# Staging tiles for the hi/lo weight blobs of the second output-projection half, at the start of the feed-forward section

A Trainium2 kernel in Tile, reviewed for correctness before it was run.

## The reference

~~~python
import jax, jax.numpy as jnp
from jax import lax
import numpy as np
D_MODEL = 2048
BATCH = 1
SEQ = 512
DEPTH = 1
D_MIX = D_MODEL
D_CONV = D_MIX // 2
CONV_WIDTH = 3
N_HEADS = 8
HEAD_DIM = 128
D_ATTN = N_HEADS * HEAD_DIM
N_KV_HEADS = 2
GQA_GROUP = N_HEADS // N_KV_HEADS
D_KV = N_KV_HEADS * HEAD_DIM
N_BRANCH = 3
CMP_LEN = 32
CMP_STRIDE = 16
CMP_HIDDEN = 256
SLC_LEN = 64
N_SLC = 16
WINDOW = 512
Q_BLOCK = 128
ROPE_THETA = 10000.0
D_FF = 4 * D_MODEL
EPS = 1e-6
FORCE_BONUS = 1e4
D_IN = 3 * D_CONV + D_ATTN + 2 * N_BRANCH * D_KV + N_BRANCH * N_HEADS
kernel_name = "hybrid_shortconv_nsa_adaln_block"
def rms_norm(x, g):
    xf = x.astype(jnp.float32)
    y = xf * lax.rsqrt(jnp.mean(xf * xf, axis=-1, keepdims=True) + EPS)
    return (y * g.astype(jnp.float32)).astype(x.dtype)
def modulate(h, shift, scale):
    return h * (1 + scale[:, None, :]) + shift[:, None, :]
def rope_tables(seq):
    inv = ROPE_THETA ** (-jnp.arange(0, HEAD_DIM, 2, dtype=jnp.float32) / HEAD_DIM)
    ang = jnp.arange(seq, dtype=jnp.float32)[:, None] * inv[None, :]
    return jnp.cos(ang), jnp.sin(ang)
def apply_rope(x, cos, sin):
    xf = x.astype(jnp.float32)
    x1, x2 = jnp.split(xf, 2, axis=-1)
    c = cos[:, None, :]
    s = sin[:, None, :]
    return jnp.concatenate([x1 * c - x2 * s, x2 * c + x1 * s], axis=-1).astype(x.dtype)
def masked_softmax(s, mask):
    s = jnp.where(mask, s, jnp.finfo(jnp.float32).min)
    p = jax.nn.softmax(s, axis=-1)
    return jnp.where(mask, p, 0.0)
def split_points():
    sizes = [D_CONV, D_CONV, D_CONV, D_ATTN] + [D_KV] * (2 * N_BRANCH) + [N_BRANCH * N_HEADS]
    return [int(v) for v in np.cumsum(sizes)[:-1]]
def short_conv_mixer(u_b, u_c, u_h, conv_w, conv_b):
    v = u_c * u_h
    S = v.shape[1]
    vp = jnp.pad(v, ((0, 0), (CONV_WIDTH - 1, 0), (0, 0)))
    z = conv_b + sum(conv_w[k] * vp[:, k:k + S] for k in range(CONV_WIDTH))
    return u_b * z
def compress(kv, pe, w1, w2):
    S = kv.shape[2]
    n_cmp = (S - CMP_LEN) // CMP_STRIDE + 1
    idx = jnp.arange(n_cmp)[:, None] * CMP_STRIDE + jnp.arange(CMP_LEN)[None, :]
    blocks = kv[:, :, idx, :] + pe
    flat = blocks.reshape(blocks.shape[:3] + (CMP_LEN * HEAD_DIM,))
    return jax.nn.gelu(flat @ w1) @ w2
def nsa_attention(q, k_cmp, v_cmp, k_slc, v_slc, k_win, v_win, gates):
    B, _, S, _ = q.shape
    n_cmp = k_cmp.shape[2]
    n_slc = S // SLC_LEN
    top = min(N_SLC, n_slc)
    n_qb = S // Q_BLOCK
    scale = HEAD_DIM ** -0.5
    cmp_end = jnp.arange(n_cmp) * CMP_STRIDE + CMP_LEN - 1
    ci = jnp.arange(n_cmp)[:, None]
    sj = jnp.arange(n_slc)[None, :]
    cmp_to_slc = ((ci * CMP_STRIDE <= sj * SLC_LEN + SLC_LEN - 1)
                  & (ci * CMP_STRIDE + CMP_LEN - 1 >= sj * SLC_LEN)).astype(jnp.float32)
    k_blocks = k_slc.reshape(B, N_KV_HEADS, n_slc, SLC_LEN, HEAD_DIM)
    v_blocks = v_slc.reshape(B, N_KV_HEADS, n_slc, SLC_LEN, HEAD_DIM)
    pad = ((0, 0), (0, 0), (WINDOW, 0), (0, 0))
    k_wp = jnp.pad(k_win, pad)
    v_wp = jnp.pad(v_win, pad)
    bi = jnp.arange(B)[:, None, None, None]
    gi = jnp.arange(N_KV_HEADS)[None, :, None, None]
    blk_ids = jnp.arange(n_slc)[None, :]
    in_blk = jnp.arange(SLC_LEN)
    def one_block(qb):
        qs = qb * Q_BLOCK
        t = qs + jnp.arange(Q_BLOCK)
        qbk = lax.dynamic_slice_in_dim(q, qs, Q_BLOCK, axis=2).reshape(
            B, N_KV_HEADS, GQA_GROUP, Q_BLOCK, HEAD_DIM)
        s = jnp.einsum('bgrqd,bgnd->bgrqn', qbk, k_cmp).astype(jnp.float32) * scale
        p_cmp = masked_softmax(s, cmp_end[None, :] <= t[:, None])
        o_cmp = jnp.einsum('bgrqn,bgnd->bgrqd', p_cmp.astype(v_cmp.dtype), v_cmp)
        imp = jnp.einsum('bgrqn,nj->bgqj', p_cmp, cmp_to_slc)
        cur = (t // SLC_LEN)[:, None]
        valid = blk_ids * SLC_LEN <= t[:, None]
        forced = (blk_ids == 0) | (blk_ids == cur) | (blk_ids == cur - 1)
        score = jnp.where(valid, imp + jnp.where(forced, FORCE_BONUS, 0.0), -1.0)
        _, sel = lax.top_k(score, top)
        k_sel = k_blocks[bi, gi, sel].reshape(B, N_KV_HEADS, Q_BLOCK, top * SLC_LEN, HEAD_DIM)
        v_sel = v_blocks[bi, gi, sel].reshape(B, N_KV_HEADS, Q_BLOCK, top * SLC_LEN, HEAD_DIM)
        pos = (sel[..., None] * SLC_LEN + in_blk).reshape(B, N_KV_HEADS, Q_BLOCK, top * SLC_LEN)
        s = jnp.einsum('bgrqd,bgqkd->bgrqk', qbk, k_sel).astype(jnp.float32) * scale
        p = masked_softmax(s, (pos <= t[:, None])[:, :, None])
        o_slc = jnp.einsum('bgrqk,bgqkd->bgrqd', p.astype(v_sel.dtype), v_sel)
        kw = lax.dynamic_slice_in_dim(k_wp, qs, WINDOW + Q_BLOCK, axis=2)
        vw = lax.dynamic_slice_in_dim(v_wp, qs, WINDOW + Q_BLOCK, axis=2)
        kpos = (qs - WINDOW + jnp.arange(WINDOW + Q_BLOCK))[None, :]
        wmask = (kpos >= 0) & (kpos <= t[:, None]) & (kpos > t[:, None] - WINDOW)
        s = jnp.einsum('bgrqd,bgkd->bgrqk', qbk, kw).astype(jnp.float32) * scale
        p = masked_softmax(s, wmask)
        o_win = jnp.einsum('bgrqk,bgkd->bgrqd', p.astype(vw.dtype), vw)
        g = lax.dynamic_slice_in_dim(gates, qs, Q_BLOCK, axis=1).reshape(
            B, Q_BLOCK, N_KV_HEADS, GQA_GROUP, N_BRANCH).transpose(0, 2, 3, 1, 4)
        return g[..., 0:1] * o_cmp + g[..., 1:2] * o_slc + g[..., 2:3] * o_win
    out = lax.map(one_block, jnp.arange(n_qb))
    return out.transpose(1, 0, 4, 2, 3, 5).reshape(B, S, D_ATTN)
def setup_inputs(seed: int = 0) -> dict:
    key = jax.random.key(seed)
    ks = jax.random.split(key, 24)
    f32 = jnp.float32
    def nrm(k, shape, s):
        return jax.random.normal(k, shape, f32) * s
    L = DEPTH
    return {
        "x": nrm(ks[0], (BATCH, SEQ, D_MODEL), 1.0),
        "c": nrm(ks[1], (BATCH, D_MODEL), 1.0),
        "w_ada": nrm(ks[2], (L, D_MODEL, 6 * D_MODEL), 0.5 * D_MODEL ** -0.5),
        "b_ada": nrm(ks[3], (L, 6 * D_MODEL), 0.02),
        "norm1_g": 1.0 + nrm(ks[4], (L, D_MODEL), 0.02),
        "w_in": nrm(ks[5], (L, D_MODEL, D_IN), D_MODEL ** -0.5),
        "conv_w": nrm(ks[6], (L, CONV_WIDTH, D_CONV), CONV_WIDTH ** -0.5),
        "conv_b": nrm(ks[7], (L, D_CONV), 0.02),
        "cmp_pe_k": nrm(ks[8], (L, CMP_LEN, HEAD_DIM), 0.1),
        "cmp_pe_v": nrm(ks[9], (L, CMP_LEN, HEAD_DIM), 0.1),
        "cmp_w1_k": nrm(ks[10], (L, CMP_LEN * HEAD_DIM, CMP_HIDDEN), (CMP_LEN * HEAD_DIM) ** -0.5),
        "cmp_w2_k": nrm(ks[11], (L, CMP_HIDDEN, HEAD_DIM), CMP_HIDDEN ** -0.5),
        "cmp_w1_v": nrm(ks[12], (L, CMP_LEN * HEAD_DIM, CMP_HIDDEN), (CMP_LEN * HEAD_DIM) ** -0.5),
        "cmp_w2_v": nrm(ks[13], (L, CMP_HIDDEN, HEAD_DIM), CMP_HIDDEN ** -0.5),
        "gnorm_conv_g": 1.0 + nrm(ks[14], (L, D_CONV), 0.02),
        "gnorm_attn_g": 1.0 + nrm(ks[15], (L, D_ATTN), 0.02),
        "w_out": nrm(ks[16], (L, D_MIX, D_MODEL), D_MIX ** -0.5),
        "norm2_g": 1.0 + nrm(ks[17], (L, D_MODEL), 0.02),
        "w_ff1": nrm(ks[18], (L, D_MODEL, D_FF), D_MODEL ** -0.5),
        "w_ff2": nrm(ks[19], (L, D_FF, D_MODEL), D_FF ** -0.5),
        "normf_g": 1.0 + nrm(ks[20], (D_MODEL,), 0.02),
    }
def reference(x, c, w_ada, b_ada, norm1_g, w_in, conv_w, conv_b, cmp_pe_k, cmp_pe_v,
              cmp_w1_k, cmp_w2_k, cmp_w1_v, cmp_w2_v, gnorm_conv_g, gnorm_attn_g,
              w_out, norm2_g, w_ff1, w_ff2, normf_g):
    B, S, _ = x.shape
    cos, sin = rope_tables(S)
    mod_all = jnp.einsum('bd,ldm->lbm', jax.nn.silu(c), w_ada) + b_ada[:, None, :]
    cuts = split_points()
    def kv_heads(t, rope):
        t = t.reshape(B, S, N_KV_HEADS, HEAD_DIM)
        if rope:
            t = apply_rope(t, cos, sin)
        return t.transpose(0, 2, 1, 3)
    for l in range(DEPTH):
        sh1, sc1, g1, sh2, sc2, g2 = jnp.split(mod_all[l], 6, axis=-1)
        h = modulate(rms_norm(x, norm1_g[l]), sh1, sc1)
        u = h @ w_in[l]
        u_b, u_c, u_h, q, kc, vc, ksl, vsl, kwn, vwn, gl = jnp.split(u, cuts, axis=-1)
        y_conv = short_conv_mixer(u_b, u_c, u_h, conv_w[l], conv_b[l])
        q = apply_rope(q.reshape(B, S, N_HEADS, HEAD_DIM), cos, sin).transpose(0, 2, 1, 3)
        k_cmp = compress(kv_heads(kc, True), cmp_pe_k[l], cmp_w1_k[l], cmp_w2_k[l])
        v_cmp = compress(kv_heads(vc, False), cmp_pe_v[l], cmp_w1_v[l], cmp_w2_v[l])
        gates = jax.nn.sigmoid(gl.astype(jnp.float32)).astype(x.dtype).reshape(
            B, S, N_HEADS, N_BRANCH)
        y_attn = nsa_attention(q, k_cmp, v_cmp, kv_heads(ksl, True), kv_heads(vsl, False),
                               kv_heads(kwn, True), kv_heads(vwn, False), gates)
        mixed = jnp.concatenate([rms_norm(y_conv, gnorm_conv_g[l]),
                                 rms_norm(y_attn, gnorm_attn_g[l])], axis=-1)
        x = x + g1[:, None, :] * (mixed @ w_out[l])
        h = modulate(rms_norm(x, norm2_g[l]), sh2, sc2)
        x = x + g2[:, None, :] * (jnp.square(jax.nn.relu(h @ w_ff1[l])) @ w_ff2[l])
    return rms_norm(x, normf_g)
_drawn_inputs = setup_inputs
def setup_inputs(seed=0):
    import zlib
    import numpy as np
    out = dict(_drawn_inputs(seed))
    spreads = {}
    factors = {'norm1_g': 7.133,
     'conv_b': 191.53,
     'cmp_pe_k': 8.0,
     'cmp_pe_v': 13.234,
     'gnorm_conv_g': 112.316,
     'gnorm_attn_g': 109.901,
     'norm2_g': 18.091,
     'normf_g': 24.011}
    for name, (base, spread) in spreads.items():
        noise = np.random.default_rng([zlib.crc32(name.encode()), seed]).standard_normal(out[name].shape)
        drawn = base * np.exp(spread * noise) if base else spread * noise
        out[name] = __import__('jax').numpy.asarray(drawn.astype(out[name].dtype))
    for name, factor in factors.items():
        out[name] = (out[name] * factor).astype(out[name].dtype)
    return out
~~~

## The kernel before

This version passed the check below.

Parts that the change does not touch are left out, as marked.

~~~python
import math
from itertools import cycle
from contextlib import ExitStack
import concourse.bass as bass
import concourse.tile as tile
from concourse import mybir
from concourse._compat import with_exitstack
F32 = mybir.dt.float32
F32R = mybir.dt.float32r
BF16 = mybir.dt.bfloat16
AF = mybir.ActivationFunctionType
OP = mybir.AluOpType
AX = mybir.AxisListType
P = 128
T = 512
D = 2048
NK = D // P
HD = 128
NG = 2
NR = 4
NQ = T // P
NCMP = (T - 32) // 16 + 1
EPS = 1e-6
NEG = -1e30
BIG = 3e38
SCALE = HD ** -0.5
BLOB = 1088
SLOT = 1024
WIDE = 1088
SHIFT = 16
VEC_W = 336 + 88
CST_W = 1281 - 1152 + 80
NMAIN = 29
NSIDE = 7
NWA = 8
NBANK = 6
NCV = 7
NU = 4
SLACK = 1.0
SOON = 10.0
STAND = 10.0
LATER = 1.3
BURST = 1.0
SPARE = 2.0
TABLE = 1.28
ROOM = 1.0
EARLIER = 30.0
V_BADA, V_N1, V_CW, V_CB, V_GC, V_GA, V_N2, V_NF, V_C, V_ID, V_END = \
    0, 96, 112, 136, 144, 152, 160, 176, 192, 208, 336
C_COS, C_SIN, C_MASK, C_CMASK, C_ROW, C_END = 0, 512, 1024, 1152, 1280, 1281
M_SH1, M_SC1, M_G1, M_SH2, M_SC2, M_G2 = range(6)
class Order:
    RATE, RUSH = 340e3, 410e3
# ... lines 54 to 133 left out
    def record(self, eng, op, real, args, kw):
# ... lines 135 to 148 left out
        for ap in outs + ins:
# ... lines 150 to 152 left out
            if name not in self.seen:
                self.seen[name] = []
                self.past[name] = []
                if ap.space != bass.MemoryType.DRAM and ap.tensor.tag == self.tag and name in read:
                    self.outer.add(name)
                elif ap.space != bass.MemoryType.DRAM and name not in read and name not in self.outer:
                    tag, bufs = ap.tensor.tag, ap.tensor.tag_meta.bufs
                    if tag == self.tag:
# ... lines 161 to 186 left out
    def emit(self):
# ... lines 188 to 211 left out
        for _, i in sorted(best[1]):
            ins = self.tc.keep_in_program_order(nodes[i].call())
            if nodes[i].born:
                if prev is not None:
                    self.tc.add_manual_dep(
# ... lines 217 to 220 left out
    def plan(self, ideal, t, fixed):
# ... lines 222 to 250 left out
        while len(out) < len(nodes):
            best = None
            for e in free:
# ... lines 254 to 257 left out
                for x, k, q in c:
                    at = max(free[e], x.ready + x.slack, wire - 2.0 if x.size else 0.0)
                    if x.born:
                        last = max(rank[n] for n in x.born)
                        if last >= len(given):
                            continue
                        at = max(at, given[last])
                    key = (at, k, x.late, x.i)
                    if best is None or key < best[0]:
# ... lines 267 to 294 left out
def hybrid_layer(ctx: ExitStack, tc: tile.TileContext, a, out):
    nc = tc.nc
    PSUM = bass.MemoryType.PSUM
    consts = ctx.enter_context(tc.tile_pool(name="consts", bufs=1))
    small = ctx.enter_context(tc.tile_pool(name="small", bufs=4))
    mainp = ctx.enter_context(tc.tile_pool(name="mainp", bufs=NMAIN))
    dram = ctx.enter_context(tc.tile_pool(name="dram", bufs=1, space=bass.MemoryType.DRAM))
    front = ExitStack()
    attc = front.enter_context(tc.tile_pool(name="attc", bufs=1))
    stage = front.enter_context(tc.tile_pool(name="stage", bufs=2))
    def slot(dtype=F32, name="m"):
        return mainp.tile([P, SLOT], dtype, name=name, tag="m")
# ... lines 307 to 309 left out
    psp = proj.enter_context(tc.tile_pool(name="psp", bufs=8, space=PSUM))
    banks = cycle([psp.tile([P, T], F32, name="ps") for _ in range(8)])
    def bank():
        return next(banks)
    vec = consts.tile([P, VEC_W], F32, name="vec")[:, :V_END]
    eps = consts.tile([P, 1], F32, name="eps")
    ones = consts.tile([P, P], F32, name="ones")
    junk = small.tile([P, 1], F32, name="junk", bufs=1)
# ... lines 318 to 330 left out
    ts = [small.tile([P, T], F32, name="t", tag="t", bufs=5) for _ in range(5)]
    scr, temps = ts[0].bitcast(BF16), cycle(ts[1:])
    accums = cycle([small.tile([P, T], F32, name="sacc", tag="acc2k", bufs=2) for _ in range(2)])
    kslc = [attc.tile([P, 2, 32 + T], F32R, name=f"kslc{g}") for g in range(NG)]
    vcmp = attc.tile([P, NG, 2, P], F32R, name="vcmp")
    causal = attc.tile([P, T], F32, name="causal")
    whl = [stage.tile([P, 2 * WIDE], F32R, name="wh") for _ in range(2)]
    whl = cycle([[t[:, :BLOB], t[:, WIDE:WIDE + BLOB]] for t in whl])
    wraw = cycle([stage.tile([P, WIDE], F32, name="raw", bufs=3)[:, :BLOB] for _ in range(3)])
    accs = cycle([small.tile([P, 2], F32, name="acc") for _ in range(4)])
# ... lines 341 to 390 left out
    cst = attc.tile([P, CST_W], F32, name="cst")[:, :C_END - C_CMASK]
# ... lines 392 to 395 left out
    mod = consts.tile([P, 96], F32, name="mod")
    aff = consts.tile([P, 2 * NK], F32, name="aff")
    cs = [pair(name="cs") for _ in range(2)]
    half = small.tile([P, 72], F32, name="half", bufs=1)[:, :NK]
    nc.scalar.activation(half, vec[:, V_C:V_ID], AF.Tanh, scale=0.5)
    nc.vector.tensor_scalar(half, half, 1.0, 0.5, op0=OP.add, op1=OP.mult)
    sc = small.tile([P, NK], F32, name="sc", bufs=1)
    nc.vector.tensor_tensor(out=sc, in0=half, in1=vec[:, V_C:V_ID], op=OP.mult)
    nc.scalar.activation(junk, half[:, 0:1], AF.Sqrt)
    first_b = small.tile([P, NK], F32, name="bg", bufs=1)
# ... lines 406 to 412 left out
    late = attc.tile([P, 4, 2, NK], F32, name="late")
    LATE = {M_G1: 0, M_SC2: 1, M_SH2: 2, M_G2: 3}
# ... lines 415 to 464 left out
    def row_bcast(bank, total, width, dst, spread=0.0, table=None):
        n = total.shape[-1]
        rs = small.tile([P, NQ], F32, name="rs")[:, :n]
# ... lines 468 to 492 left out
    side = proj.enter_context(tc.tile_pool(name="side", bufs=NSIDE, reuse_waits="tile"))
# ... lines 494 to 524 left out
    sides = [side.tile([P, 2, T], F32R, name="h") for _ in range(NSIDE)]
# ... lines 526 to 549 left out
    def root(st):
        sq = norm[0]
        nc.vector.tensor_tensor(out=sq[:, 0], in0=sq[:, 0], in1=sq[:, 1], op=OP.add)
        with floating():
# ... lines 554 to 558 left out
            rs = small.tile([P, NQ], F32, name="rs")
# ... lines 560 to 575 left out
    wb = small.tile([P, 16], F32, name="wb", bufs=1)
# ... lines 577 to 649 left out
    BY_PART = (0, 1, 2, 3)
# ... lines 651 to 665 left out
    for s, (name, k) in enumerate(steps[:-1]):
        grp = 0 if name == "w_kv" else 1
        width = (8, NCV)[grp]
        first, last = (grp, k) in begins and k == 0, (grp, k) in finals
        if (grp, k) in begins:
            ps = [bank() for _ in range(width)]
            for n in range(width) if k else ():
                if k == NU:
                    nc.vector.tensor_tensor(out=ps[n], in0=part[grp, n], in1=rb, op=OP.mult)
                elif n % 2:
                    nc.vector.tensor_copy(ps[n], part[grp, n])
                else:
# ... lines 678 to 706 left out
        if s > 1 and plain:
            squares(plain.pop(0))
        if last:
            for n in range(width):
                if (grp, n) not in part:
# ... lines 712 to 878 left out
    gates = attc.tile([P, NQ, NG, NR, 3], F32, name="gates")
# ... lines 880 to 958 left out
    pa = att.enter_context(tc.tile_pool(name="pa", bufs=8, reuse_waits="tile"))
    psw = att.enter_context(tc.tile_pool(name="psw", bufs=2, space=PSUM, reuse_waits="tile"))
    pss = att.enter_context(tc.tile_pool(name="pss", bufs=3, space=PSUM, reuse_waits="tile"))
    pst = att.enter_context(tc.tile_pool(name="pst", bufs=2, space=PSUM, reuse_waits="tile"))
    psv = att.enter_context(tc.tile_pool(name="psv", bufs=1, space=PSUM, reuse_waits="tile"))
    ssq = attc.tile([P, NG, NQ], F32, name="ssq")
# ... lines 965 to 968 left out
    pws = cycle([psw.tile([P, T], F32, name="pw") for _ in range(2)])
    scores = cycle([pss.tile([P, T], F32, name="s") for _ in range(3)])
    turned = cycle([pst.tile([P, T], F32, name="pt") for _ in range(2)])
    pvs = cycle([psv.tile([P, T], F32, name="pv")])
    ps_ = cycle([pa.tile([P, T], F32, name="p") for _ in range(8)])
    tts = cycle([pa.tile([P, 2, T], F32R, name="tt", bufs=3) for _ in range(3)])
    pcs = cycle([attc.tile([P, NR + 3, 32], F32, name="pc", bufs=2) for _ in range(2)])
    cols4 = {n: cycle([small.tile([P, NR], F32, name=n) for _ in range(4)]) for n in ("nm", "sm", "cf", "rs")}
# ... lines 977 to 989 left out
    def attention(g, qb):
        L = (qb + 1) * P
# ... lines 992 to 1007 left out
                    nc.tensor.matmul(s[:, :w], q[:, 0, qc], kt[:, 0, c0:c0 + w], start=True, stop=False)
                    nc.tensor.matmul(s[:, :w], q[:, 0, qc], kt[:, 1, c0:c0 + w], start=False, stop=False)
                    nc.tensor.matmul(s[:, :w], q[:, 1, qc], kt[:, 0, c0:c0 + w], start=False, stop=True)
                p = next(ps_)
                nc.vector.tensor_tensor_reduce(out=p[:, :L], in0=s[:, o:w], in1=causal[:, T - L:], scale=-1.0,
                                               scalar=BIG, op0=OP.add, op1=OP.min,
                                               accum_out=nm[:, r:r + 1])
                nc.scalar.activation(p[:, :L], p[:, :L], AF.Exp, bias=nm[:, r:r + 1], scale=-1.0,
                                     accum_out=sm[:, r:r + 1])
                exps.append(order.nodes[-1].i)
                if o:
                    nc.vector.tensor_tensor(out=pc[:, r], in0=s[:, :o], in1=cm, op=OP.add)
                probs[b, r] = p
            nc.vector.reciprocal(cf, sm)
            nc.vector.tensor_tensor(out=cf, in0=cf, in1=gates[:, qb, g, :, b], op=OP.mult)
            for r in range(NR):
                p = probs[b, r]
                nc.vector.tensor_scalar(p[:, :L], p[:, :L], cf[:, r:r + 1], None, op0=OP.mult)
        if L == T:
            s = next(scores)
            with lane(1):
                for r in range(NR):
                    q = qs[g * NR + r]
                    mm3(s[:, r * 32:r * 32 + 32], q[:, 0, qc], q[:, 1, qc], kslc[g][:, 0, :32],
                        kslc[g][:, 1, :32], True, True)
            nc.vector.tensor_tensor(out=pc, in0=s[:, :P].rearrange("p (r n) -> p r n", r=NR),
                                    in1=cm[:, None, :].to_broadcast([P, NR, 32]), op=OP.add)
        nm, sm, cf = (next(cols4[n]) for n in ("nm", "sm", "cf"))
        nc.vector.tensor_reduce(out=nm, in_=pc, axis=AX.X, op=OP.max, negate=True)
        nc.vector.tensor_tensor(out=pc, in0=pc, in1=nm[:, :, None].to_broadcast([P, NR, 32]), op=OP.add)
        nc.scalar.activation(pc, pc, AF.Exp)
        if g and L == T:
            exps.append(order.nodes[-1].i)
            order.extra = TABLE
            nc.scalar.activation(junk, eps, AF.Sqrt)
            order.nodes[-1].preds.update(exps)
            order.extra = 0.0
        nc.vector.tensor_reduce(out=sm, in_=pc, axis=AX.X, op=OP.add)
        nc.vector.reciprocal(cf, sm)
        if qb == 0:
            nc.vector.scalar_tensor_tensor(out=cf, in0=cf, scalar=rowv, in1=gates[:, qb, g, :, 0],
                                           op0=OP.mult, op1=OP.mult)
        else:
            nc.vector.tensor_tensor(out=cf, in0=cf, in1=gates[:, qb, g, :, 0], op=OP.mult)
        nc.vector.tensor_tensor(out=pc, in0=pc, in1=cf[:, :, None].to_broadcast([P, NR, 32]), op=OP.mult)
        pv = next(pvs)
        for b in (1, 2):
            for kb in range(qb + 1):
                pt = next(turned)
                for r in range(NR):
                    nc.tensor.transpose(pt[:, r * P:(r + 1) * P], probs[b, r][:, kb * P:(kb + 1) * P], ident)
                tt = next(tts)
                split(tt, pt)
                v = vv[g, kb][:, :, (b - 1) * P:b * P]
                mm3(pv, v[:, 0], v[:, 1], tt[:, 0], tt[:, 1], b == 1 and kb == 0, b == 2 and kb == qb)
            if b == 1:
                pt = next(turned)
                pcf = pcx.rearrange("p r n -> p (r n)")
                for r in range(NR):
                    nc.tensor.transpose(pt[:, r * P:(r + 1) * P], pcf[:, r * 32:r * 32 + P], ident)
                tt = next(tts)
                split(tt, pt)
                mm3(pv, vcmp[:, g, 0], vcmp[:, g, 1], tt[:, 0], tt[:, 1], False, False)
        sq = temp(name="sq")
        nc.scalar.activation(sq, pv, AF.Square)
        for r in range(NR):
            j = g * NR + r
            nc.scalar.activation(ya[j][:, qc], pv[:, r * P:(r + 1) * P], AF.Copy, scale=vec[:, V_GA + j:V_GA + j + 1])
        sr = temp([P, P], name="sr")
        nc.vector.tensor_reduce(out=sr, in_=sq.rearrange("p (r t) -> p t r", r=NR), axis=AX.X, op=OP.add)
        st = next(turned)
        nc.tensor.matmul(st[:, 0:1], sr, ones[:, 0:1], start=True, stop=True)
        nc.vector.tensor_copy(ssq[:, g, qb:qb + 1], st[:, 0:1])
    for m in range(2):
        out_conv(m)
    tot = small.tile([P, NQ], F32, name="tot")
    ra = accum("rc")
    def attention_norm(q0, q1):
        c = slice(q0 * P, q1 * P)
        nc.vector.tensor_tensor(out=tot[:, q0:q1], in0=ssq[:, 0, q0:q1], in1=ssq[:, 1, q0:q1], op=OP.add)
        with floating():
            row_bcast(lambda: next(turned), tot[:, q0:q1], 1024, ra[:, c], table=AF.Exp if q0 == 0 else None)
        for y in yp:
            nc.vector.tensor_tensor(out=y[:, :, c], in0=y[:, :, c],
                                    in1=ra[:, None, c].to_broadcast([P, 2, c.stop - c.start]), op=OP.mult)
    ya, yp = [], []
    m = 2
    for g in range(NG):
        for r in range(NR):
            if r % 2 == 0:
                y2 = pair(name="ya")
                yp.append(y2)
            ya.append(y2[:, r % 2])
        for qb in range(NQ):
            attention(g, qb)
            if g and qb == 1:
                attention_norm(0, 2)
            if g == 0:
                head(NR + qb)
            for _ in range(1 + (g and qb < 3)):
                out_conv(m)
                m += 1
    mixa = []
    with wanted():
        attention_norm(2, 4)
        for j in range(8):
            mt = pair(F32R, name="mixa")
            order.keep(mt)
            split(mt, ya[j])
            mixa.append(mt)
    while m < NK:
        out_conv(m)
        m += 1
    oa = [weights(a["w_oa"][k]) for k in range(2)]
    order.emit()
    att.close()
    front.close()
    nc = order = Order(tc, x1[0].tensor.tag, NMAIN, pace=0.000444)
    order.wide = (0.235, 0.00205)
    ffn = ExitStack()
    ffp = ffn.enter_context(tc.tile_pool(name="ffp", bufs=2, reuse_waits="tile"))
    psf = ffn.enter_context(tc.tile_pool(name="psf", bufs=8, space=PSUM, reuse_waits="tile"))
    HT = T // 2
    rw = cycle([ffp.tile([P, 1024], F32, name="rw", tag=f"rw{i}", bufs=1) for i in range(6)])
    hl = cycle([ffp.tile([P, 2048 + 4 * SHIFT], F32R, name="hl", tag=f"hl{i}", bufs=1) for i in range(3)][::-1])
    class Low:
        def __init__(self, t, at, moved):
            self.t, self.at, self.moved = t, at, moved
        def __getitem__(self, cols):
            a, b = cols[1].start, cols[1].stop
            o = self.at + (SHIFT if self.moved and a >= 7 * P else 0)
            return self.t[:, o + a:o + b]
        def parts(self):
            return [slice(0, 7 * P), slice(7 * P, 8 * P)] if self.moved else [slice(0, 8 * P)]
    place = [0]
    ffp.tile([P, SHIFT], F32, name="shift", bufs=1)
    sg = {t: cycle([ffp.tile([P, 1024], d, name="sg", bufs=2) for _ in range(2)])
          for t, d in (("first", F32R), ("sums", F32), ("last", F32R))}
    gt = cycle([ffp.tile([P, 2, 2, HT], F32R, name="gt", bufs=3) for _ in range(3)])
    gb = cycle([ffp.tile([P, 2, HT], F32R, name="gb", bufs=1)])
    p1s = cycle([ffp.tile([P, HT], F32, name="p1", bufs=3) for _ in range(3)])
    banks = [psf.tile([P, T], F32, name="pf") for _ in range(8)]
    banks = cycle(banks[2:] + banks[:2])
    LO, HI = slice(0, HT), slice(HT, T)
    halves = (LO, HI)
    whole = slice(0, T)
    def bankf():
        return next(banks)
    def raw_blob(src):
        raw = next(rw)
        nc.sync.dma_start(out=raw, in_=src)
        return raw
    def hl_tile(moved=False):
        t, o = next(hl), place[0] * SHIFT
        return t[:, o:o + 1024], Low(t, 1024 + o, moved)
    def hilo(dst, src, minus=False):
        high, low = dst
        nc.scalar.activation(high, src, AF.Copy, scale=-1.0 if minus else 1.0)
        for c in low.parts() if isinstance(low, Low) else [slice(0, 1024)]:
            x, h = src[:, c], high[:, c].bitcast(F32)
            if minus:
                nc.vector.scalar_tensor_tensor(out=low[:, c], in0=x, scalar=-1.0, in1=h,
                                               op0=OP.mult, op1=OP.subtract)
            else:
                nc.vector.tensor_tensor(out=low[:, c], in0=x, in1=h, op=OP.subtract)
        return dst
    def square_into(sacc, xm, c, first):
        if first:
            nc.scalar.activation(sacc[:, c], xm, AF.Square)
        else:
            sq = temp(name="sq")[:, c]
            nc.scalar.activation(sq, xm, AF.Square)
            nc.vector.tensor_tensor(out=sacc[:, c], in0=sacc[:, c], in1=sq, op=OP.add)
    def residual(ps, m, c):
        xm = x1[m // 2][:, m % 2, c]
        nc.vector.scalar_tensor_tensor(out=xm, in0=ps, scalar=col(M_G1, m), in1=xm,
                                       op0=OP.mult, op1=OP.add)
        square_into(sacc, xm, c, m == 0)
    x1d = [dram.tile([P, 2, T], F32, name=f"x1d{i}") for i in range(NK // 2)]
    sacc = accum()
    pm = [bankf() for _ in range(8)]
    for k in range(8):
        wh, wl = oa[k] if k < 2 else hilo(hl_tile(), raw_blob(a["w_oa"][k]))
        for i in range(8):
            s = slice(i * P, (i + 1) * P)
            mm3(pm[i], wh[:, s], wl[:, s], mixa[k][:, 0], mixa[k][:, 1], k == 0, k == 7)
    for i in range(8):
        residual(pm[i][:, whole], i, whole)
        if i % 2:
            nc.gpsimd.dma_start(out=x1d[i // 2], in_=x1[i // 2])
    place[0] = 1
    kept = []
    for i in range(8):
        if i < 3:
            dst = hl_tile()
        elif i == 3:
            dst = [next(sg["first"]) for _ in range(2)]
        elif i == 4:
            dst = [next(gt).rearrange("p a b c -> p (a b c)")
                   for _ in range(2)]
        else:
            dst = [slot(F32R, name="kw")[:, :1024] for _ in range(2)]
        kept.append(hilo(dst, raw_blob(a["w_oa2"][i])))
    def late_out(hf):
        ps = [bankf() for _ in range(4)]
        for i in range(8):
            wh, wl = kept[i]
            for k in range(8):
                s = slice(k * P, (k + 1) * P)
                mm3(ps[i % 4][:, halves[i // 4]], wh[:, s], wl[:, s], mixa[k][:, 0, halves[hf]],
                    mixa[k][:, 1, halves[hf]], k == 0, k == 7)
        for i in range(8):
            c = halves[hf]
            residual(ps[i % 4][:, halves[i // 4]], 8 + i, c)
            if i % 2:
                j = 4 + i // 2
                nc.gpsimd.dma_start(out=x1d[j][:, :, c], in_=x1[j][:, :, c])
    B1, U6, T5, B2, T7, B3, T4 = range(7)
    r2 = accum("rc")
    tok = [[None] * 4 for _ in range(7)]
    def tslot():
        return slot(F32R, name="tk")[:, :4 * HT].rearrange("p (k h t) -> p k h t", k=2, h=2)
    def tsplit(dst, src):
        nc.scalar.activation(dst[:, :, 0], src, AF.Copy)
        nc.vector.tensor_tensor(out=dst[:, :, 1], in0=src, in1=dst[:, :, 0].bitcast(F32), op=OP.subtract)
    def sub(dst, x, y, op=OP.subtract):
        nc.vector.tensor_tensor(out=dst, in0=x, in1=y, op=op)
    def normed(kp, hf):
        c = halves[hf]
        x = x1[kp]
        t = temp((P, 2, HT), name="xr")
        nc.vector.tensor_tensor(out=t, in0=x[:, :, c], in1=r2[:, None, c].to_broadcast([P, 2, HT]),
                                op=OP.mult)
        for u in range(2):
            k = 2 * kp + u
            nc.scalar.activation(x[:, u, c], t[:, u], AF.Identity, scale=aff[:, NK + k:NK + k + 1],
                                 bias=col(M_SH2, k))
    def half_norm(hf, dst):
        with floating():
            row_norm(bankf, sacc, D, dst, 2 * hf, 2 * hf + 2, ROOM, ROOM)
    def low_tokens():
        for kp in range(8):
            normed(kp, 0)
            for u, i in ((0, B1), (1, B2)):
                if kp % 2 == 0:
                    tok[i][kp // 2] = tslot()
                split(tok[i][kp // 2][:, kp % 2], x1[kp][:, u, LO])
    def high_tokens():
        for q in range(4):
            tok[T5][q], tok[B3][q] = tslot(), tslot()
            t5 = temp((P, 2, HT), name="t5")
            for j in range(2):
                x = x1[2 * q + j]
                normed(2 * q + j, 1)
                sub(t5[:, j], x[:, 0, HI], x[:, 0, LO])
                split(tok[B3][q][:, j], x[:, 1, HI])
            tsplit(tok[T5][q], t5)
        for q in range(4):
            t7, u6, t4 = [temp((P, 2, HT), name="t") for _ in range(3)]
            for j in range(2):
                x = x1[2 * q + j]
                sub(t7[:, j], x[:, 0, HI], x[:, 1, HI])
                sub(u6[:, j], x[:, 0, LO], t7[:, j])
                sub(t4[:, j], x[:, 1, LO], u6[:, j])
            for i, t in ((T7, t7), (U6, u6), (T4, t4)):
                tok[i][q] = tslot()
                tsplit(tok[i][q], t)
    def operands(raw, n, minus=False):
        def tile(i):
            return hl_tile(n < 6 or n % 7 == i)
        a11, a21, a22, a12 = raw
        s1, s2 = [next(sg["sums"]) for _ in range(2)]
        sub(s1, a21, a22, OP.add)
        sub(s2, s1, a11, OP.add)
        yield hilo(tile(0), a11)
        yield hilo(tile(1), s2)
        yield hilo(tile(2), s1, minus)
        yield hilo(tile(3), a12)
        sub(a21, a21, a11, OP.add)
        yield hilo(tile(4), a21)
        sub(s2, s2, a12, OP.add)
        yield hilo(tile(5), s2)
        yield hilo(tile(6), a22)
    def run(ps, w, toks, first, last, base=0, n=8, c=LO):
        wh, wl = w
        for k in range(n):
            s = slice((base + k) * P, (base + k + 1) * P)
            t = toks[k // 2][:, k % 2]
            mm3(ps[:, c], wh[:, s], wl[:, s], t[:, 0], t[:, 1], first and k == 0, last and k == n - 1, True)
    CHAIN = {B1: ("a", True, False), U6: ("b", True, False), T5: ("c", True, False),
             B2: ("a", False, True), T7: ("b", False, False), B3: ("c", False, True),
             T4: ("b", False, True)}
    gd = [[[dram.tile([P, 2, 2, HT], F32R, name=f"g{f}_{i}_{j}") for j in range(2)] for i in range(7)]
          for f in range(8)]
    g12d = [dram.tile([P, 2, 2, HT], F32R, name=f"g7_{j}") for j in range(2)]
    def outcome(p, x, y, zv):
        z, v = zv
        sub(z[:, 0], x[:, 0], y[:, 1])
        sub(z[:, 1], y[:, 1], y[:, 0])
        sub(v[:, 0], z[:, 0], y[:, 0], OP.add)
        sub(v[:, 1], x[:, 1], v[:, 0])
        for src, idx in ((x, (B1, B2)), (z, (T5, T7)), (v, (U6, T4))):
            g = next(gt)
            tsplit(g, src)
            for j in range(2):
                nc.gpsimd.dma_start(out=gd[p // 4][idx[j]][p % 4 // 2][:, p % 2], in_=g[:, j])
        for j, dst in enumerate((gd[p // 4][B3], g12d) if p >= 28 else (gd[p // 4][B3],)):
            g = temp((P, 2, HT), F32R, name="g12") if j else next(gb)
            split(g, y[:, j])
            nc.gpsimd.dma_start(out=dst[p % 4 // 2][:, p % 2], in_=g)
    def ff1(p):
        raw = [raw_blob(a["w_f1"][p, b]) for b in range(4)]
        ps = {}
        x, y = temp((P, 2, HT), name="gx"), temp((P, 2, HT), name="gy")
        for i, w in enumerate(operands(raw, p, True)):
            ch, first, last = CHAIN[i]
            if first:
                ps[ch] = bankf()
            run(ps[ch], w, tok[i], first, True)
            b = ps[ch][:, :HT]
            if i == B1:
                p1 = next(p1s)
                nc.scalar.activation(p1, b, AF.Copy)
            elif i == U6:
                sub(y[:, 1], p1, b)
            elif i == T5:
                sub(y[:, 0], b, p1, OP.add)
            elif i == B2:
                nc.scalar.activation(x[:, 0], b, AF.Relu)
            elif i == T7:
                sub(y[:, 0], b, y[:, 0])
            elif i == B3:
                sub(y[:, 1], b, y[:, 1], OP.add)
                nc.scalar.activation(y, y, AF.Relu)
                nc.scalar.activation(y, y, AF.Square)
            elif i == T4:
                sub(x[:, 1], b, p1)
                nc.scalar.activation(x[:, 1], x[:, 1], AF.Relu)
        nc.scalar.activation(x, x, AF.Square)
        outcome(p, x, y, [temp((P, 2, HT), name="gz") for _ in range(2)])
    A11, A21, A22, A12 = range(4)
    NP = 3
    plan = [(p, b, i, u, 0, i == B1) for p in range(NP)
            for b, i, u in ((A11, B1, 0), (A21, B1, 1), (A12, B2, 0), (A22, B2, 1))]
    for p, blobs in ((2, (A21, A12, A22, A11)), (0, (A21, A22, A11, A12)), (1, (A11, A21, A12, A22))):
        for n, b in enumerate(blobs):
            u = int(b in (A21, A22))
            plan.append((p, b, T5 if b in (A11, A21) else B3, u, 1,
                         all((c in (A21, A22)) != u for c in blobs[:n])))
    makes = {0: (5,), 2: (6,), 4: (7,), 5: (8,), 6: (9,), 7: (10,), 8: (11,), 12: (15,), 13: (18,), 14: (19,),
             15: (20,), 18: (21,), 19: (22,), 20: (23,)}
    stay = {12: 9, 13: 10, 14: 11, 16: 1, 17: 3}
    made, results, firsts = {}, {}, {}
    spare = slot(name="snap")[:, :1024]
    def make(n):
        p, b = plan[n][:2]
        if n == 1:
            dst = [next(sg["first"]) for _ in range(2)]
        elif n == 3:
            dst = [next(gt).rearrange("p a b c -> p (a b c)")
                   for _ in range(2)]
        else:
            dst = hl_tile(True)
        made[n] = hilo(dst, raw_blob(a["w_f1"][p, b]))
    def results_of(p):
        x, y, z, v = [temp((P, 2, HT)) for _ in range(4)]
        for u in range(2):
            nc.scalar.activation(x[:, u], results[p, u][:, LO], AF.Relu)
            sub(y[:, 1 - u], firsts[p, u], results[p, u][:, HI], OP.add)
        nc.scalar.activation(x, x, AF.Square)
        nc.scalar.activation(y, y, AF.Relu)
        nc.scalar.activation(y, y, AF.Square)
        outcome(p, x, y, (z, v))
    def part(n):
        p, b, i, u, hf, first = plan[n]
        if hf == 0 and first:
            results[p, u] = bankf()
        run(results[p, u], made[stay.get(n, n)], tok[i], first, True, c=halves[hf])
        if i == B1:
            firsts[p, u] = spare[:, (2 * p + u) * HT:(2 * p + u + 1) * HT] if p < 2 \
                else next(p1s)
            nc.scalar.activation(firsts[p, u], results[p, u][:, LO], AF.Copy)
        for m in makes.get(n, ()):
            make(m)
    late_out(0)
    half_norm(0, r2)
    low_tokens()
    late_out(1)
    for n in range(5):
        make(n)
    for n in range(12):
        part(n)
    half_norm(1, r2)
    high_tokens()
    for n in range(12, 24):
        part(n)
        if n in (17, 19, 23):
            results_of({17: 2, 19: 0, 23: 1}[n])
    for p in range(NP, 32):
        ff1(p)
    ngate = consts.tile([P, NK], F32, name="ngate")
# ... lines 1409 to 1438 left out
    def finish_low(parts):
# ... lines 1440 to 1448 left out
        rs = small.tile([P, NQ], F32, name="rs")[:, :2]
# ... lines 1450 to 1481 left out
    def plain(q):
# ... lines 1483 to 1487 left out
        for b in (0, 3, 1, 2):
            dst = hl_tile() if b != 2 else [next(sg["last"]) for _ in range(2)]
            w[b] = hilo(dst, raw_blob(a["w_f2"][28 + q, b]))
        lone = temp(name="lone")
# ... lines 1492 to 1510 left out
    for f in range(8):
        for i in range(7):
# ... lines 1513 to 1515 left out
            if f == 0 and i == T5:
                residual_pairs()
        last = f == 7
        for q in range(3 if last else 4):
            raw = [raw_blob(a["w_f2"][4 * f + q, b]) for b in range(4)]
            ps = [{}, {}]
            for i, w in enumerate(operands(raw, 4 * f + q)):
# ... lines 1523 to 1525 left out
                for j in range(2):
# ... lines 1527 to 1532 left out
                    if i == B1:
                        if f == 0:
                            nc.scalar.activation(base[mp], b, AF.Copy)
                        else:
                            sub(base[mp], b, base[mp], OP.add)
                        if last:
                            shared(mp)
                    elif i == U6:
                        update(m, HI, b, True)
                    elif i == T5:
                        update(m + 1, HI, b, True)
                    elif i == B2:
                        update(m, LO, b)
                        if last:
                            final(m, LO)
                    elif i == T7:
                        update(m + 1, HI, b)
                        if last:
                            final(m + 1, HI)
                    elif i == B3:
                        update(m, HI, b)
                        if last:
                            final(m, HI)
                    else:
                        update(m + 1, LO, b)
                        if last:
                            final(m + 1, LO)
    plain(3)
# ... lines 1561 to 1620 left out
OUT_SHAPE = (2, D * T // 2)
# ... lines 1622 to 1626 left out
def kernel(**inputs):
# ... lines 1628 to 1633 left out
    args = {k[3:]: nc.dram_tensor(k, v.shape, mybir.dt.from_np(v.dtype), kind="ExternalInput").ap()
            for k, v in arrays.items()}
    out = nc.dram_tensor("out", OUT_SHAPE, F32, kind="ExternalOutput").ap()
# ... lines 1637 to 1641 left out
~~~

## The change

The second half of the output projection keeps eight weight blobs resident as hi/lo pairs while `late_out` runs once per token half. Blobs 5 to 7 took their pairs from the main slot pool, which the token operands also draw on. The change puts blob 6 into the two F32R staging tiles `sg["last"]`, which otherwise serve only the closing `plain(3)` step. That leaves two more main slots for token tiles during this phase.

~~~diff
--- before.py
+++ after.py
@@ -1204,8 +1204,10 @@
             dst = [next(sg["first"]) for _ in range(2)]
         elif i == 4:
             dst = [next(gt).rearrange("p a b c -> p (a b c)")
                    for _ in range(2)]
+        elif i == 6:
+            dst = [next(sg["last"]) for _ in range(2)]
         else:
             dst = [slot(F32R, name="kw")[:, :1024] for _ in range(2)]
         kept.append(hilo(dst, raw_blob(a["w_oa2"][i])))
     def late_out(hf):
~~~

## The check

The check is the build for the chip, then a run in the instruction-level simulator with its race detector on. The run must end, and the outputs must be finite and agree with the reference within bounds. The ways it can end:

A. it passes
B. a data race: two accesses to the same memory (SBUF, PSUM or DRAM) that nothing orders, a PSUM bank conflict among them
C. a semaphore race: a wait that different increments can meet, or an increment or clear that is not ordered with a wait and can change what the wait sees
D. deadlock or hang: instructions wait on each other for ever, whether the build finds the cycle, the simulator stops, or the run times out
E. NaN or inf turns up in an output or on the way
F. wrong values: finite, but they differ from the reference by more than the check allows
G. a read of memory that was never written or still holds another tile's data, or an access out of bounds
H. the build refuses the kernel: no space, an operand or instruction that the hardware rules do not allow, or a check of the builder such as low-precision accumulation
I. the chip stops the program with an error

## The review, before the run

The values computed are unchanged, so the question is where the two `sg["last"]` tiles live and for how long.

**Slots of `sg` (highest risk).** All six tiles come from one expression: `ffp.tile([P, 1024], d, name="sg", bufs=2) for _ in range(2)`, run for "first", "sums" and "last". No `tag=` is given, unlike `rw` and `hl`, whose tags carry an index. The six tiles therefore share one tag with two slots. "first" and "last" have the same dtype and shape, so separate sets make sense only as successive lifetimes of the same 2 x 4 KiB per partition.

A slot is taken at a tile's first write and freed only after its last access.

Lifetimes before the change:
- "first" is written for `kept[3]`. `make(1)` writes it again, because the cycle has length two and returns the same tiles. Its last read is part 16, through `stay = {..., 16: 1, ...}`.
- "sums" is first written in `operands` for `ff1(3)`, after part 23 in code order. Its last access is in the final `operands` of the `w_f2` loop.
- "last" is first written in `plain(3)`, after that loop.

These three lifetimes are disjoint and in order, so two slots are enough.

Lifetimes after the change:
- `kept[3]` writes first[0] and first[1], so both slots are taken.
- `kept[6]` then makes the first write to last[0] and last[1], the third and fourth tiles of a two-slot tag. They must wait until "first" is released.
- "first" is released after part 16, which runs `made[1]` on `tok[T5]` (`plan[16]` is p=0, A21, second half). `tok[T5]` comes from `high_tokens`, which needs `half_norm(1, r2)` and x1 from `late_out(1)`.
- `late_out` loops over all eight `kept` entries, including `kept[6]`. That closes the cycle: `kept[6]` waits for part 16, and part 16 waits for `kept[6]`.

There is a second cycle. "last" is used again in `plain(3)`, so it stays live until the end. "sums", now written after it, would wait for `plain(3)`. That step follows feed-forward results that need `operands`, and so need "sums".

**Can reordering avoid this?** No. The edges are true data dependences plus the release rule. First writes within a tag also follow code order. `Order` can move other ready work, but it cannot end "first" before its later reads. Its hidden tag bookkeeping in `record` might meet the cycle first; either way the build cannot finish a schedule.

**Could stale data be read instead?** That would need the slot handed over while "first" still has accessors. A release depends on every accessor, so the wait is kept and no overwrite happens.

**Checked and found safe:**
- Shape and dtype: [P, 1024] F32R, the same as `slot(F32R, name="kw")[:, :1024]`. `hilo` takes its plain-tile branch, `[slice(0, 1024)]`, and writes every column.
- Indexing in `late_out`: `wh[:, s]` and `wl[:, s]` with s up to 1024, in bounds.
- Main pool: two fewer `kw` tiles, so pressure there falls.
- `gt`: `kept[4]` is untouched. That cycle has three tiles on `bufs=3`, so each tile owns a slot and can be borrowed early. `sg` differs here, with six tiles on two slots.
- PSUM banks, accumulation flags and DRAM traffic are untouched.
- Numerics: the same hi/lo split of the same blob.

**Least trusted place:** `dst = [next(sg["last"]) for _ in range(2)]` at `i == 6`, while `sg["first"]` still holds `kept[3]`.

The only escape would be separate tags for the three sets. The missing `tag=` and the three-lifetime design argue against that.

Chances: A 4%, B 1%, C 0.5%, D 90%, E 0.5%, F 1%, G 1.5%, H 1.5%, I 0%.
Forecast: D.

## The result

The version deadlocked.

~~~text
DeadlockException: Deadlock detected!
Tile sg_5521 (needed by I-6035, InstActivation from kernel.py::140) is waiting for a slot of tag 'sg' (without tag= or offset=, a tile's tag is its name) of pool 'ffp' (bufs=2); all of that tag's slots are held by sg_5517, sg_5518.
If the tiles on a line above must be live at the same time, raise bufs= for their tag or give some of them another tag.
  line 1639, in kernel: with tile.TileContext(nc) as tc:
~~~

## Why

**The fault.** One line makes three pairs of tiles: `sg = {t: cycle([ffp.tile([P, 1024], d, name="sg", bufs=2) for _ in range(2)])`. It runs for "first", "sums" and "last". No `tag=` is given, so all six tiles share tag 'sg', and that tag has two slots. The added `dst = [next(sg["last"]) for _ in range(2)]` at `i == 6` brings "last" to life while "first" is still in use.

**Order in the code.**
1. Holder: `kept[3]` writes both "first" tiles (`elif i == 3`). Both slots are now taken.
2. Waiter: `kept[6]`, three trips later in the same loop, makes the first write to "last"[0].
3. `late_out(0)` and `late_out(1)` each read all eight entries of `kept`, `kept[6]` included.
4. `make(1)` writes "first" again, because the cycle holds only two tiles.
5. `part(16)` reads "first" for the last time in the lines shown: `stay` maps 16 to 1, and `plan[16]` is p=0, A21, `T5`, second half.

**Who waits for whom.** `kept[6]` waits for "first" to be released, which comes after `part(16)`. That part needs `tok[T5]`, made in `high_tokens` from x1 normalised by `half_norm(1, r2)`. The norm uses `sacc`, which sums every row block, including the one `late_out(1)` computes from `kept[6]`. Apart from the wait for the slot, the circle is made of data dependences, so reordering other ready work cannot open it.

**The message.** The six tiles are made one after another. If the number goes up by one per tile, sg_5517 and sg_5518 are the "first" pair, the next two are "sums", and sg_5521 is "last"[0]. The waiting instruction is an `InstActivation`. In `hilo` the first write is `nc.scalar.activation(high, src, AF.Copy, ...)`, and `high` is `dst[0]`.

**A second circle.** "last" is written again in `plain(3)`, so it would stay live until then, while "sums" is first written in between. With six `rw` tiles, the blob that `plain` splits into "last" reuses the tile of the final loop's second raw, `a21`. `sub(s1, a21, a22, OP.add)` reads that tile and writes "sums". So the end of "last" needs "sums", and "sums" would need a slot from "last". This count assumes the lines left out take no `rw` tile in between. The tool reported only the first circle.

**Repair.** No repair is shown. The smallest is to delete the two added lines, so that `kept[6]` takes its tiles from `slot(F32R, name="kw")` again. That gives the text of the version before, which passed. It is a cure: the three pairs again live one after the other.

To keep the borrowing, `bufs=4` for 'sg' would hold "first" and "last" together, and "sums" could take the slots of "first" after `part(16)` (not run). It costs two more tiles of 4 KiB per partition; nothing shown says that the space is there.

The dtype, the shape and `hilo` itself have nothing to do with the fault.

## On a chip

The build stops, so no program exists that could run on a chip. The checker's objection is not a formality: by the code, handing over the slot early would overwrite the `kept[3]` weights before `late_out` has read them, which would give wrong sums. This rests on the kernel's code and the tool message; nothing was run on a chip.

## The review in hindsight

The review forecast D and named the cause. The deciding step was reading the tag from the missing `tag=`: "The six tiles therefore share one tag with two slots." It then listed the first and last use of each pair, and followed `stay = {..., 16: 1, ...}` to `part(16)` to find when "first" is released. The message agrees: the tag is 'sg', it has two slots, and the waiter is the fifth tile counted from the first holder.

"The only escape would be separate tags for the three sets" holds for the code as printed, where `bufs=2` is written out; as a list of repairs it would be too narrow, since the tool itself also offers raising `bufs=`. One statement is weaker than the rest. The second cycle was argued from "feed-forward results that need `operands`", although most of the body of `plain` is left out. The reuse of the `rw` tiles, visible in `raw_blob`, `operands` and the first lines of `plain`, supports it better. Neither point touches the forecast.

## What to carry to other kernels

Before borrowing an idle-looking tile, find its tag and count all tiles made under that tag against `bufs=`; a tile without `tag=` or `offset=` takes its name as tag, so one comprehension can put several sets on the same slots. Write down the first write and last access of every tile of the tag, including reads through index tables such as `stay`. If a new early use makes two lifetimes overlap and the slots do not cover both, check whether the holder's last reader depends on the waiter; if it does, the build deadlocks.
